# A change to a kernel

A Trainium2 kernel in raw Bass. Each change is traced through the code before it is run; then its result is given, and at the end why.

## The inputs

From the reference program:

~~~python
D_MODEL = 1024
BATCH = 1
SEQ = 128
DEPTH = 2
DEC_BATCH = 1
DEC_SEQ = 512
PAST_LEN = 128
GRID_W = 64
N_HEADS = 8
HEAD_K = 128
HEAD_V = 128
HK = N_HEADS * HEAD_K
HV = N_HEADS * HEAD_V
QKV_W = 2 * HK + HV
N_PROJ = QKV_W + HV + 4 * N_HEADS
CONV_K = 5
CHUNK = 64
POOL_WINDOWS = (2, 4, 8, 16)
N_POOL_GROUPS = 4
GC = D_MODEL // N_POOL_GROUPS
D_FF = 2816
N_EXPERTS = 8
TOP_K = 2
D_FF_E = 1408
N_DN = (DEPTH + 1) // 2
N_POOL = DEPTH // 2
N_DENSE = (DEPTH + 1) // 2
N_MOE = DEPTH // 2
ALPHA = (2.0 * DEPTH) ** 0.25
BETA_INIT = (8.0 * DEPTH) ** -0.25
EPS = 1e-6
kernel_name = 'hybrid_deltanet_pool_dit_step'
_drawn_inputs = setup_inputs
def setup_inputs(seed: int = 0) -> dict:
    key = jax.random.key(seed)
    ks = jax.random.split(key, 32)
    f32 = jnp.float32
    def nrm(k, shape, s):
        return jax.random.normal(k, shape, f32) * s
    dt = jnp.exp(jax.random.uniform(ks[12], (N_DN, 2, N_HEADS), f32, math.log(1e-3), math.log(1e-1)))
    return {
        'x_prompt': nrm(ks[0], (BATCH, SEQ, D_MODEL), 1.0),
        'x_sample': nrm(ks[1], (DEC_BATCH, DEC_SEQ, D_MODEL), 1.0),
        'state_dn': nrm(ks[2], (DEC_BATCH, N_DN, 2, N_HEADS, HEAD_K, HEAD_V), 0.1),
        'c': nrm(ks[3], (DEC_BATCH, D_MODEL), 1.0),
        'c_ctx': nrm(ks[4], (D_MODEL,), 1.0),
        'ada_w': nrm(ks[5], (DEPTH, D_MODEL, 6 * D_MODEL), 0.5 * D_MODEL ** -0.5),
        'ada_b': nrm(ks[6], (DEPTH, 6 * D_MODEL), 0.02),
        'ln_g': 1.0 + nrm(ks[7], (DEPTH, 2, D_MODEL), 0.02),
        'ln_b': nrm(ks[8], (DEPTH, 2, D_MODEL), 0.02),
        'dn_w_in': nrm(ks[9], (N_DN, D_MODEL, N_PROJ), D_MODEL ** -0.5),
        'dn_conv': nrm(ks[10], (N_DN, CONV_K, QKV_W), CONV_K ** -0.5),
        'dn_a_log': jnp.log(jax.random.uniform(ks[11], (N_DN, 2, N_HEADS), f32, 1.0, 16.0)),
        'dn_dt_bias': dt + jnp.log(-jnp.expm1(-dt)),
        'dn_norm_g': 1.0 + nrm(ks[13], (N_DN, HEAD_V), 0.02),
        'dn_w_out': nrm(ks[14], (N_DN, HV, D_MODEL), HV ** -0.5 * BETA_INIT),
        'pool_w': nrm(ks[15], (N_POOL, N_POOL_GROUPS, GC, GC), GC ** -0.5 * BETA_INIT),
        'pool_b': nrm(ks[16], (N_POOL, D_MODEL), 0.02),
        'pool_scale': 1.0 + nrm(ks[17], (N_POOL, D_MODEL), 0.02),
        'ffn_w_gu': nrm(ks[18], (N_DENSE, D_MODEL, 2 * D_FF), D_MODEL ** -0.5),
        'ffn_w_down': nrm(ks[19], (N_DENSE, D_FF, D_MODEL), D_FF ** -0.5 * BETA_INIT),
        'moe_router': nrm(ks[20], (N_MOE, D_MODEL, N_EXPERTS), D_MODEL ** -0.5),
        'moe_w_gu': nrm(ks[21], (N_MOE, N_EXPERTS, D_MODEL, 2 * D_FF_E), D_MODEL ** -0.5),
        'moe_w_down': nrm(ks[22], (N_MOE, N_EXPERTS, D_FF_E, D_MODEL), D_FF_E ** -0.5 * BETA_INIT),
    }
def setup_inputs(seed=0):
    import zlib
    import numpy as np
    out = dict(_drawn_inputs(seed))
    spreads = {}
    factors = {'state_dn': 8.0, 'dn_norm_g': 8.0, 'pool_b': 8.0, 'pool_scale': 8.0}
    for name, (base, spread) in spreads.items():
        noise = np.random.default_rng([zlib.crc32(name.encode()), seed]).standard_normal(out[name].shape)
        drawn = base * np.exp(spread * noise) if base else spread * noise
        out[name] = __import__('jax').numpy.asarray(drawn.astype(out[name].dtype))
    for name, factor in factors.items():
        out[name] = (out[name] * factor).astype(out[name].dtype)
    return out
~~~

## The kernel

This version passes the check below. Parts that the changes do not touch are left out, as marked.

~~~python
from contextlib import ExitStack
import numpy as np
import concourse.bass as bass
from concourse import mybir
F32 = mybir.dt.float32
F32R = mybir.dt.float32r
I32 = mybir.dt.int32
U32 = mybir.dt.uint32
ALU = mybir.AluOpType
ACT = mybir.ActivationFunctionType
AX = mybir.AxisListType
P = 128
D = 1024
KD = D // P
T = 5
NT = T * P
H = 8
# ... lines 18 to 22 left out
EPS = 1e-6
RING = 3
LEVELS = 7
SLOTS = 18
# ... lines 27 to 30 left out
CHUNKS = 4
# ... lines 32 to 93 left out
def backbone(nc, A, out_prompt, out_sample, out_state, mod_dram, xs_dram, ys_dram, xpark, combo_dram):
    with ExitStack() as ctx:
        def sb(name, shape, dt=F32):
            return ctx.enter_context(nc.sbuf_tensor(name, shape, dt))
# ... lines 98 to 106 left out
        x = sb("x", [P, T, D])
# ... lines 108 to 122 left out
        gates5 = sb("gates5", [P, 12, T, 16])
        ss = sb("ss", [P, 8, T])
        mhalf = sb("mhalf", [P, T])
# ... lines 126 to 131 stand in the diff
        ctx = ctx_all
        rt = sb("rt", [P, 12, T, 8])
        before = sb("before", [P, 3, T, 12])
        cnt = sb("cnt", [P, 4, 24])
        marks = sb("marks", [P, 8, T])
        tiles_before = sb("tiles_before", [P, 3, T + 4, 8])
        tbl = sb("tbl", [P, 2, 16], I32)
        pos = sb("pos", [P, 2, T], I32)
        gates2 = sb("gates2", [P, 2, T])
# ... lines 141 to 186 left out
        combo = flat[:, P:P + 15 * KD].rearrange("p (r i) -> p r i", i=KD)
# ... lines 188 to 190 left out
        sc2, sh2 = first_rows[:, 0:2, :], first_rows[:, 2:4, :]
        h_tile, ln0_g, ln0_b = second_rows[:, 0:2, :], second_rows[:, 2, :], second_rows[:, 3, :]
        ctx = ExitStack()
        end_rows = sb("end_rows", [P, KD, NT])
        norm_rows = sb("norm_rows", [P, KD, NT])
        sb("end_second", [P, T, D])
        yA = sb("yA", [P, T, D])
        yB = hrow
        def end_row(r):
            return end_rows[:, 2 * r:2 * r + 2, P:NT]
# ... lines 201 to 265 left out
        names = """consts_in x_in small_in once_ps cond_ready ada_ps ada_sb bias_in mod_out mod_zero
            slot_free modcol_ready xt_ps xt_ready xh_ready xl_ready z_ready gate_step gate_act q_k_v_ps conv_in conv_step
            silu_done tok_ps sq_done v_ready ss_ps chunk_high chunk_low_dve chunk_low_pool wm_step ss_done rn_step qkn head_ps qkT_ready
            gram_ps gram_sb gm_ready decay_ps ex_ready a_step w_step inv_init inv_swapped off_ready vt_ps vt_sb
            upd_x_ps upd_y_ps inv_upd r_ready kdec_ready u_ps wt_ps u_sb wt_sb s_read_ps s_add_ps vn_ready o_upd
# ... lines 271 to 277 stand in the diff
        slot_loaded = [[sem(f"slot_loaded{i}_{half}") for half in ("first", "second")] for i in range(RING)]
        ada_in = [sem(f"ada_in{i}") for i in range(RING)]
# ... lines 280 to 288 left out
        ring_of[0].base = 8 + CHUNKS * H + OUT_SLOTS
# ... lines 290 to 294 left out
        def col_bc(ap):
            return ap.to_broadcast([P, T, P])
        def mat_bc(m):
            return cmat(m, 1).to_broadcast([P, T, P])
        def halves(b):
            return slice(HB * b, HB * b + HB)
        def diag_bc(m, d):
            return cmat(m, 1)[:, :, halves(d)].to_broadcast([P, T, HB])
# ... lines 303 to 305 left out
        LB = AB0
# ... lines 307 to 320 left out
            return rn, rc
        def this_expert(eng, rn, rc):
# ... lines 323 to 328 stand in the diff
        @block.sync
        def _(sp):
            ring = Ring()
            sp.dma_start(cm[:, 0:POOL, :], A["consts"][:, 0:POOL, :]).then_inc(S["consts_in"], 16)
            sp.dma_start(condr[0:8, :], A["c_ctx"].rearrange("(k p) -> k p", p=P)).then_inc(S["small_in"], 16)
            sp.dma_start(condr[8:16, :], A["c"][0].rearrange("(k p) -> k p", p=P)).then_inc(S["small_in"], 16)
            sp.dma_start(convr[:, :], A["dn_conv"][0].rearrange("j (c p) -> (j c) p", p=P)).then_inc(S["small_in"], 16)
            def quarters(dst, src):
                n, w = dst.shape[1] // 2, dst.shape[2] // 2
                if n:
                    return [(dst[:, 0:n, :], src[:, 0:n, :]), (dst[:, n:2 * n, :], src[:, n:2 * n, :])]
                return [(dst[:, :, 0:w], src[:, :, 0:w]), (dst[:, :, w:2 * w], src[:, :, w:2 * w])]
            def fill(k, parts, i=0, per=0, l=None):
# ... lines 342 to 347 left out
                for half, pieces in enumerate(parts(ring.slot(k))):
                    if l is not None:
                        sp.wait_ge(slot_split[half], k + 1 + i * per + 36 * l)
                    for dst, src in pieces:
                        sp.dma_start(dst, src).then_inc(slot_loaded[ring.slot(k)][half], 16)
# ... lines 353 to 365 left out
            sp.dma_start(x[:, 0, :], A["x_prompt"][0]).then_inc(S["x_in"], 16)
            sp.dma_start(x[:, 1:T, :], A["x_sample"][0].rearrange("(t p) d -> p t d", p=P)).then_inc(S["x_in"], 16)
# ... lines 368 to 370 left out
            sp.dma_start(cmd[:, :, :], A["consts"][:, N_CONST:, :]).then_inc(S["consts_in"], 16)
            sp.dma_start(wab[:, :, :], A["dn_w_in"][0].rearrange("(k p) n -> p k n", p=P)[:, :, 4096:4128]).then_inc(S["small_in"], 16)
            sp.dma_start(rw[:, :, :], A["moe_router"][0].rearrange("(k p) n -> p k n", p=P)).then_inc(S["small_in"], 16)
            sp.dma_start(dtb[:, :], A["dn_dt_bias"][0].rearrange("d h -> (d h)").partition_broadcast(P)).then_inc(S["small_in"], 16)
            sp.dma_start(alog[:, :], A["dn_a_log"][0].rearrange("d h -> (d h)").partition_broadcast(P)).then_inc(S["small_in"], 16)
            sp.dma_start(ngcol[:, :], A["dn_norm_g"][0].rearrange("(p o) -> p o", o=1)).then_inc(S["small_in"], 16)
# ... lines 377 to 394 left out
            def out_load(k, half, n, h):
                s = out_ring.slot(k)
                for dst, src in quarters(wring[:, s, 2 * half:2 * half + 2, :],
                                         A["dn_w_out"][0].rearrange("(k p) n -> p k n", p=P)[:, h:h + 2, 512 * n:512 * n + 512]):
                    sp.dma_start(dst, src).then_inc(slot_loaded[s][half], 16)
# ... lines 400 to 408 left out
            for hd in range(H):
                for b, ahead in enumerate((2, 3, None, 4, 5)):
# ... lines 411 to 415 left out
                    elif ahead and q < CHUNKS * H + RING:
                        k = q - CHUNKS * H
                        sp.wait_ge(S["slot_free"], 2 * (KD + CHUNKS * H + k + 1))
# ... lines 419 to 424 left out
            sp.dma_start(cm[:, POOL:N_CONST, :], A["consts"][:, POOL:N_CONST, :]).then_inc(S["consts_in"], 16)
            sp.dma_start(x[:, 0, :], A["x_prompt"][0]).then_inc(S["x_in"], 16)
            sp.dma_start(x[:, 1:T, :], A["x_sample"][0].rearrange("(t p) d -> p t d", p=P)).then_inc(S["x_in"], 16)
            for half in range(2):
                out_skip(3, half)
            sp.wait_ge(S["slot_free"], 2 * RING + 2 * (KD + CHUNKS * H) + 4)
# ... lines 431 to 433 left out
            ring.base += CHUNKS * H + OUT_SLOTS
            def zero_rows(e, k):
                some = xs_dram[bass.ds((18 * e + k) * 64, 64), :].rearrange("r (c a d) -> (r c) a d", c=2, d=256)
                sp.dma_start(some, zeros[:, :].rearrange("p (o d) -> p o d", o=1).to_broadcast([P, 2, 256]))\
# ... lines 438 to 452 left out
                    n, a = (k - 12) // 3, (k - 12) % 3
                    fill(k, cols512(down_w, 4 * a, 4 if a < 2 else 3, 512 * n), e, 18, l)
            wd = A["ffn_w_down"][0].rearrange("(e f) d -> e f d", f=FE)
# ... lines 456 to 461 stand in the diff
                    expert_fill(0, e, k, gu0, wd[e], (e * FE, e * FE + 2 * FE))
                    zero_rows(e, k)
                    if e == 0 and k == 3:
                        sp.wait_ge(S["mod_out"], 32 * 5)
                        for r in range(2):
                            sp.dma_start(raw[:, 5 * r:5 * r + 5, :], mod_dram[1, r, 0:5 * D].rearrange("(w p i) -> p w i", w=5, p=P))\
                                .then_inc(S["raw_in"], 16)
                        for i, src in enumerate((A["ln_g"][0, 1], A["ln_b"][0, 1], A["ln_g"][1, 0], A["ln_b"][1, 0],
# ... lines 470 to 477 stand in the diff
            ring.base += 36
            sp.wait_ge(F[0]["gu_ps"], 12 * T)
            sp.wait_ge(S["raw_in"], 16 * 9)
            for i in range(5):
                row_load(rows[:, i, :], combo_dram[i], "mid_rows_in")
            for r in range(2):
                row_load(gs_rows[:, r, :], combo_dram[GS + r], "gs_in")
            sp.wait_ge(F[0]["hT_ps"], 12 * T)
            for r in range(2):
                sp.dma_start(pool_bias[r], combo_dram[BIAS + r:BIAS + r + 1, :]).then_inc(S["pool_bias_in"], 16)
            row_load(g2_mod[0], combo_dram[G2], "h2_rows_in")
            row_load(b2_mod[0], combo_dram[B2], "h2_rows_in")
            wp = A["pool_w"][0].rearrange("g (k p) n -> p (g k) n", p=P)
# ... lines 491 to 493 left out
            for k in range(2):
                for half, pieces in enumerate(parts(ring.slot(k))):
                    for split in slot_split:
                        sp.wait_ge(split, 37 + k)
                    for dst, src in pieces:
                        sp.dma_start(dst, src).then_inc(slot_loaded[ring.slot(k)][half], 16)
# ... lines 500 to 511 left out
            for t in range(T):
                sp.dma_start(xpark[t * P:(t + 1) * P, :], x[:, t, :]).then_inc(S["x_parked"], 16)
# ... lines 514 to 521 left out
            for r, src in enumerate((mod_dram[1, 0, 5 * D:6 * D], mod_dram[1, 1, 5 * D:6 * D], A["ln_g"][1, 1], A["ln_b"][1, 1])):
                sp.dma_start(end_row(r), src.partition_broadcast(P).rearrange("p (a n) -> p a n", a=2)).then_inc(S["end_rows"], 16)
# ... lines 524 to 533 left out
            sp.wait_ge(S["x_parked"], 16 * T)
            sp.dma_start(x[:, :, :], xpark.rearrange("(t p) d -> p t d", p=P)).then_inc(S["x_back"], 16)
            for t in range(T):
                sp.wait_ge(S["end_out"], 2 * t + 2)
# ... lines 538 to 540 left out
        def _(pe):
# ... lines 542 to 754 left out
            def inversion(h):
                nx = h + 1 < H
# ... lines 757 to 819 left out
            def scan(h):
                nx = h + 1 < H
# ... lines 822 to 906 left out
                pe.wait_ge(S["h_tiles"], 2 * t + 2)
# ... lines 908 to 1135 left out
        def _(pool):
# ... lines 1137 to 1162 left out
            def o_scale(h):
                pool.wait_ge(S["sso_done"], 2 * h + 2)
                pool.tensor_tensor(ss[:, 7, :], ss[:, 6, :], mhalf[:, :], ALU.pow).then_inc(S["rno_step"], 1)
# ... lines 1166 to 1209 left out
            for h in range(H):
                for n in range(2):
                    off_mask(h, n)
                if h:
                    o_scale(h - 1)
# ... lines 1215 to 1231 left out
                    off_mask(h, n)
                if h + 1 < H:
                    gate_masks(h + 1)
# ... lines 1235 to 1252 stand in the diff
            pool.memset(cnt[:, 0, 16:24], 1.0)
            for i in range(T):
                ins = pool.memset(marks[:, :, i], P * i + 0.5 if i else -0.5)
            ins.then_inc(S["pool_const"], 1)
            for t in range(T):
                pool.wait_ge(S["ln_step"], T + 2 * t + 2)
                pool.tensor_scalar(rstd[:, 0, t:t + 1], lnmv[:, t, 1:2], EPS, None, ALU.add).then_inc(S["ln_rstd"], 1)
                pool.wait_ge(S["ln_rstd"], 2 * t + 1)
                pool.tensor_tensor(rstd[:, 1, t:t + 1], rstd[:, 0, t:t + 1], mhalf[:, 0:1], ALU.pow).then_inc(S["ln_rstd"], 1)
# ... lines 1262 to 1272 left out
            def root(t, stats, done):
                pool.wait_ge(S["ln_step"], stats)
                pool.tensor_scalar(rstd[:, 0, t:t + 1], lnmv[:, t, 1:2], EPS, None, ALU.add).then_inc(S["ln_rstd"], 1)
                pool.wait_ge(S["ln_rstd"], done - 1)
                pool.tensor_tensor(rstd[:, 1, t:t + 1], rstd[:, 0, t:t + 1], mhalf[:, 0:1], ALU.pow).then_inc(S["ln_rstd"], 1)
# ... lines 1278 to 1289 left out
            total = pool.value_load(tbl[0:1, 1, 8:9], min_val=8, max_val=SLOTS - 1)
# ... lines 1291 to 1296 left out
            for t in range(T):
                for i, dst in enumerate((yA, yB)):
                    pool.indirect_dma_start(dst[:, t, :], None, ys_dram[:, :],
# ... lines 1300 to 1307 stand in the diff
        def _(act):
            act.sem_inc(S["oT_ready"], 1)
# ... lines 1310 to 1318 left out
            def load_bias(g):
                layer, c0 = MOD_GROUPS[g]
                for r in range(2):
                    act.dma_start(mod_rows(g, r), A["ada_b"][layer][c0:c0 + 2048].rearrange("(j n) -> j n", n=512))\
                        .then_inc(S["bias_in"], 16)
            def store_mod(g):
                layer, c0 = MOD_GROUPS[g]
                act.wait_ge(S["ada_sb"], 1 + last_burst(g))
                for r in range(2):
                    act.dma_start(mod_dram[layer, r, c0:c0 + 2048].rearrange("(j n) -> j n", n=512), mod_rows(g, r))\
                        .then_inc(S["mod_out"], 16)
# ... lines 1330 to 1332 left out
            def x_high(t):
                act.wait_ge(S["xt_ready"], t + 1)
                act.wait_ge(S["xt_upper"], t + 1)
                act.activation(xh[:, :, t * P:(t + 1) * P], xT[:, :, t * P:(t + 1) * P], ACT.Copy).then_inc(S["xh_ready"], 1)
            def chunk_high(q):
# ... lines 1338 to 1342 left out
                act.activation(chunk_hi(q)[:, :, :], chunk_of(wring, q), ACT.Copy).then_inc(S["chunk_high"], 1)
            act.wait_ge(S["modcol_ready"], 1)
            for t in range(T):
                r = 1 if t else 0
                act.wait_ge(S["xt_ps"], t + 1)
                for k in range(KD // 2, KD):
                    ins = act.activation(xT[:, k, t * P:(t + 1) * P], PP[t % 4][:, k * P:(k + 1) * P], ACT.Identity,
                                         scale=modcol[:, 1, r, k:k + 1], bias=modcol[:, 0, r, k:k + 1])
# ... lines 1351 to 1357 left out
            act.activation(gates5[:, SPA, :, :], gates5[:, SPA, :, :], ACT.Exp, scale=-1.0).then_inc(S["gate_act"], 1)
            act.activation(gates5[:, TMP, :, :], gates5[:, AB0, :, :], ACT.Exp, scale=-1.0).then_inc(S["gate_act"], 1)
            act.activation(alog[:, :], alog[:, :], ACT.Exp).then_inc(S["gate_act"], 1)
            act.wait_ge(S["gate_act"], 1)
            act.activation(gates5[:, SPB, :, :], gates5[:, SPA, :, :], ACT.Ln, bias=1.0).then_inc(S["gate_act"], 1)
            act.wait_ge(S["gate_step"], 8)
            act.activation(gates5[:, LB, :, :], gates5[:, TMP, :, :], ACT.Ln).then_inc(S["gate_act"], 1)
            def conv_input(h, pos):
                act.wait_ge(S["q_k_v_ps"], CHUNKS * h + pos + 1)
# ... lines 1367 to 1374 left out
                act.activation(cbuf[:, c, 6 + HALF:6 + NT], bank(b1)[:, 0:HALF], ACT.Copy).then_inc(S["conv_in"], 1)
            def z_silu(h):
                act.wait_ge(S["q_k_v_ps"], CHUNKS * h + 4)
                if h >= 5:
                    act.wait_ge(S["mod_out"], 32 * (2 if h == 5 else 3))
# ... lines 1380 to 1386 left out
            def k_squares(h):
# ... lines 1388 to 1390 left out
                act.activation(sq[:, 0:NT], PP[2][:, 0:NT], ACT.Square).then_inc(S["sq_done"], 1)
            def q_squares(h):
                act.wait_ge(S["silu_done"], 3 * h + 2)
                act.wait_ge(S["ss_done"], 2 * h + 1)
                act.activation(sq, cv_of(0, h), ACT.Square).then_inc(S["sq_done"], 1)
            def k_columns(h):
# ... lines 1397 to 1399 left out
                act.activation(kT, PP[2][:, 0:NT], ACT.Copy).then_inc(S["qkT_ready"], 1)
            def grams(h, i):
# ... lines 1402 to 1407 left out
                act.activation(qk if i else kk, PP[3 - i][:, 0:NT], ACT.Copy).then_inc(S["gram_sb"], 1)
            def decay_a(h, d):
# ... lines 1410 to 1412 left out
                for t in range(T):
                    cols = slice(t * P, (t + 1) * P)
                    ins = act.activation(ex[:, EXA[d], cols], PP[3 - d][:, cols], ACT.Exp,
                                         bias=gates5[:, LB, t, h + 8 * d:h + 8 * d + 1])
# ... lines 1417 to 1420 left out
            def v_tokens(h):
# ... lines 1422 to 1424 left out
                act.activation(vv, PP[3][:, 0:NT], ACT.Copy).then_inc(S["v_ready"], 1)
            def vt_copy(h, n):
# ... lines 1427 to 1429 left out
                act.activation(vt[rows_of, d, :], PP[d][rows_of, 0:NC], ACT.Copy).then_inc(S["vt_sb"], 1)
            def out_square(h):
                act.wait_ge(S["o_upd"], 18 * (h + 1))
                if h + 1 < H:
                    act.wait_ge(S["gram_ps"], 2 * (h + 2))
                act.activation(sqo, oacc, ACT.Square).then_inc(S["sqo_done"], 1)
            def inversion(h):
                nx = h + 1 < H
                if h:
                    act.wait_ge(S["s_read_ps"], 8 * h)
# ... lines 1440 to 1445 stand in the diff
                    conv_input(h + 1, 0)
                vt_copy(h, 4)
# ... lines 1448 to 1450 left out
                if nx:
                    chunk_high(CHUNKS * (h + 1) + 2)
                vt_copy(h, 8)
                vt_copy(h, 9)
                if nx:
# ... lines 1456 to 1458 left out
                if nx:
                    chunk_high(CHUNKS * (h + 1) + 3)
# ... lines 1461 to 1464 left out
                if h + 2 < H:
                    chunk_high(CHUNKS * (h + 2))
                if nx:
                    z_silu(h + 1)
# ... lines 1469 to 1474 stand in the diff
                    k_squares(h + 1)
                for d in range(2):
                    act.wait_ge(S["u_ps"], h * 2 + (d + 1))
                    act.activation(u_all(d), PP[d][:, 0:NT], ACT.Copy).then_inc(S["u_sb"], 1)
                for d in range(2):
                    act.wait_ge(S["wt_ps"], h * 2 + (d + 1))
                    act.activation(wT(d), PP[d][:, 0:NT], ACT.Copy).then_inc(S["wt_sb"], 1)
                for d in range(2):
                    act.wait_ge(S["s_add_ps"], h * 10 + (d + 1))
                    act.wait_ge(S["state_out"], h * 32 + 1)
                    act.activation(state_new[:, d, :], bank(2 * d + 1)[:, 0:P], ACT.Copy).then_inc(S["sp_ready"], 1)
# ... lines 1486 to 1488 left out
                if nx:
# ... lines 1490 to 1537 left out
            def ffn(l):
# ... lines 1539 to 1619 left out
                else:
# ... lines 1621 to 1625 left out
                    for t in range(1, T):
                        with act.If(n0 > t):
                            if t == 1:
                                act.wait_ge(S["xs_scattered"], 160)
                                act.wait_ge(S["x_parked"], 16 * T)
# ... lines 1631 to 1633 left out
                def expert(e, n, c):
                    n2 = T
                    for j in range(6):
                        high_after(4 * j, e, c, n)
                        if l and j == 1:
                            act.wait_ge(S["xs_scattered"], 160)
                            act.wait_ge(S["x_parked"], 16 * T)
# ... lines 1641 to 1676 left out
            for t in range(T):
# ... lines 1678 to 1680 left out
                act.activation(pT[:, t % 2, :], PP[t % 2][:, :], ACT.Copy).then_inc(S["poolT_sb"], 1)
            def first_high(k, s):
                act.wait_ge(slot_loaded[ring_of[1].slot(k)][s], ring_of[1].loaded(k))
                act.activation(whi[:, 2 * k + s, :, :], wring[:, ring_of[1].slot(k), 2 * s:2 * s + 2, :], ACT.Copy)\
# ... lines 1685 to 1687 left out
            for t in range(T):
# ... lines 1689 to 1692 left out
                act.activation(hcol[:, :, t * P:(t + 1) * P], PP[t % 2][:, :].rearrange("p (k t) -> p k t", k=KD), ACT.Copy)\
                    .then_inc(S["hcol_ready"], 1)
            act.wait_ge(S["once_ps"], 6 + T - 1)
            act.activation(lgT[:, 0:512], PP[3][0:8, 0:512], ACT.Copy).then_inc(S["hcol_ready"], 1)
            act.wait_ge(S["hcol_ps"], T + 1)
            act.activation(iota, bank(4)[:, 0:P], ACT.Copy).then_inc(S["hcol_ready"], 1)
            act.wait_ge(S["once_ps"], 6 + T)
            act.activation(lgT[:, 512:NT], PP[3][0:8, 512:NT], ACT.Copy).then_inc(S["hcol_ready"], 1)
# ... lines 1701 to 1709 stand in the diff
            dve.tensor_copy(convw[:, :, :].rearrange("p j c -> p (j c)"), PP[3][:, 512:632]).then_inc(S["mod_zero"], 1)
            dve.memset(xinvT[:, :, :, :], 0.0)
            dve.memset(cs[:, :, :], 0.0).then_inc(S["mod_zero"], 1)
# ... lines 1713 to 1724 left out
                dve.tensor_tensor(mod_acc(g), mod_acc(g), out, ALU.add).then_inc(S["ada_sb"], 1)
# ... lines 1726 to 1746 left out
            for t in range(T):
                cols = slice(t * P, (t + 1) * P)
                dve.wait_ge(S["xh_ready"], t + 1)
                dve.tensor_tensor(xl[:, :, cols], xT[:, :, cols], xh[:, :, cols].bitcast(F32), ALU.subtract).then_inc(S["xl_ready"], 1)
# ... lines 1751 to 1791 left out
            def k_sums(h):
# ... lines 1793 to 1795 left out
                dve.tensor_scalar(ss[:, 0, :], ss[:, 1, :], EPS, None, ALU.add).then_inc(S["ss_done"], 1)
            def q_sums(h):
                dve.wait_ge(S["ss_ps"], h + 1)
                dve.tensor_scalar(ss[:, 2 + h % 2, :], PP[2][:, 500:505], EPS, EPS * P, ALU.add, ALU.mult).then_inc(S["ss_done"], 1)
# ... lines 1800 to 1831 left out
            def update(h, n):
# ... lines 1833 to 1840 left out
                if n < 10:
                    dve.tensor_tensor(invT[:, d, :], invT[:, d, :], PP[d][:, 0:NC], ALU.subtract).then_inc(S["inv_upd"], 1)
# ... lines 1843 to 1851 left out
                if n < 12:
                    dve.wait_ge(S["upd_y_ps"], h * 10 + (n - 1))
                    dve.tensor_tensor(inv[:, d, :], inv[:, d, :], PP[2 + d][:, 0:NC], ALU.subtract).then_inc(S["inv_upd"], 1)
# ... lines 1855 to 1861 left out
            def out_gated(h):
                dve.wait_ge(S["rno_step"], h + 1)
                dve.tensor_tensor(per_tile(oacc), per_tile(oacc), col_bc(ss[:, 7, :].rearrange("p (t o) -> p t o", o=1)), ALU.mult)\
                    .then_inc(S["og_step"], 1)
            def out_columns(h):
                dve.wait_ge(S["ogT_ps"], h + 1)
                dve.wait_ge(S["z_ready"], h + 1)
                for cols, src in ((slice(0, 512), bank(1)), (slice(512, NT), bank(3)[:, 0:P])):
                    ins = dve.scalar_tensor_tensor(oT[:, h, cols], src, ngcol[:, 0:1], oT[:, h, cols], ALU.mult, ALU.mult)
# ... lines 1871 to 1880 stand in the diff
                mod_add(BURSTS * h)
                swapped_start(h)
# ... lines 1883 to 1886 left out
                if nx:
                    chunk_low(CHUNKS * (h + 1) + 1)
# ... lines 1889 to 1898 left out
                if nx:
                    chunk_low(CHUNKS * (h + 1) + 2)
# ... lines 1901 to 1916 left out
            def scan(h):
                nx = h + 1 < H
# ... lines 1919 to 1923 left out
                for k in range(T):
                    for d in range(2):
                        t = k if d == 0 or k == 0 else T - k
                        tt = slice(t * P, (t + 1) * P)
                        if k:
# ... lines 1929 to 1935 left out
                            else:
                                dve.wait_ge(S["o_upd"], h * 18 + n_o)
                                ins = dve.scalar_tensor_tensor(oacc[:, tt], bank(2 * d)[:, P:2 * P], eg, oacc[:, tt],
                                                               ALU.mult, ALU.add)
                            ins.then_inc(S["o_upd"], 1)
# ... lines 1941 to 1945 left out
                    for d in range(2):
# ... lines 1947 to 1963 left out
                        else:
                            dve.wait_ge(S["o_upd"], h * 18 + n_o)
                            ins = dve.tensor_tensor(oacc[:, tt], oacc[:, tt], bank(2 * d + 1)[:, P:2 * P], ALU.add)
                        ins.then_inc(S["o_upd"], 1)
                        n_o += 1
                    if nx and k == 0:
                        conv(h + 1, 2, 2, 5)
                assert n_o == 18
            for part in range(3):
                conv(0, part, 0, 5)
                if part < 2:
                    chunk_low(part + 2)
# ... lines 1976 to 1988 left out
            def rstep(ins):
                res_n[0] += 1
# ... lines 1991 to 2003 stand in the diff
                dve.wait_ge(S["res_ps"], T * n + t + 1)
                v = rstep(dve.tensor_tensor(tmp, bank(out_bank(n, t)), g1_rows[1 if t else 0][:, cols], ALU.mult))
# ... lines 2006 to 2008 left out
                dve.bn_stats(lnst[:, t, n, :], x[:, t, cols]).then_inc(S["ln_step"], 1)
            def h_row(t):
# ... lines 2011 to 2017 stand in the diff
                dve.wait_ge(S["h_tiles"], 2 * t + 1)
# ... lines 2019 to 2024 stand in the diff
            def add_y(e, a, t):
                b = t if a == 0 or t > 1 else 5 + t
# ... lines 2027 to 2037 left out
            def y_stats(t, a):
                dve.wait_ge(S["ffn_res"], (2 + a) * T + t + 1)
                dve.bn_stats(lnst[:, t, a, :], x[:, t, 512 * a:512 * a + 512]).then_inc(S["ln_step"], 1)
            def mid_rows():
                def pair(w):
                    return raw[:, w:w + 6:5, :]
                def both(r):
                    return raw[:, r:r + 1, :].to_broadcast([P, 2, KD])
                dve.wait_ge(S["raw_in"], 16 * 8)
                dve.scalar_tensor_tensor(combo[:, G1:G1 + 2, :], pair(1), 1.0, both(10), ALU.add, ALU.mult).then_inc(S["combo_step"], 1)
                dve.scalar_tensor_tensor(combo[:, B1:B1 + 2, :], pair(1), 1.0, both(11), ALU.add, ALU.mult).then_inc(S["combo_step"], 1)
                dve.scalar_tensor_tensor(combo[:, G2:G2 + 2, :], pair(4), 1.0, both(12), ALU.add, ALU.mult).then_inc(S["combo_step"], 1)
                dve.scalar_tensor_tensor(combo[:, B2:B2 + 2, :], pair(4), 1.0, both(13), ALU.add, ALU.mult).then_inc(S["combo_step"], 1)
# ... lines 2051 to 2061 stand in the diff
            for t in range(T):
                residual0(0, t)
            def ffn(l):
                f = F[l]
                ring_v = ring_of[l]
                def low(k, e):
# ... lines 2068 to 2070 left out
                    dve.tensor_tensor(wlo[:, hs, :, 0:w], wring[:, ring_v.slot(k), 0:2, 0:w],
                                      whi[:, hs, :, 0:w].bitcast(F32), ALU.subtract).then_inc(slot_split[0], 1)
                def xs_low(i, t, g, b):
                    dve.wait_ge(f["xTh_ready"], 2 * (i + t) + (g + 2))
                    dst = (slice(None), slice(4 * g, 4 * g + 4), slice(t * P, (t + 1) * P))
                    dve.tensor_tensor(xTl[dst], bank(b).rearrange("p (k t) -> p k t", k=4), xTh[dst].bitcast(F32),
                                      ALU.subtract).then_inc(f["xTl_ready"], 1)
                def h_low(q0, n, j):
                    nk = 2 if j < 5 else 1
                    with dve.Fori(0, n) as t:
                        dve.wait_ge(f["hTh_ready"], q0 + t + 2)
                        dve.tensor_tensor(hTl[:, 2 * j:2 * j + nk, bass.ds(t * P, P)],
                                          bank(7)[:, 0:nk * P].rearrange("p (k t) -> p k t", k=nk),
                                          hTh[:, 2 * j:2 * j + nk, bass.ds(t * P, P)].bitcast(F32), ALU.subtract)\
# ... lines 2085 to 2098 left out
                if l == 0:
                    for t in range(T + 2):
                        if t < T:
                            residual0(1, t)
                            dve.wait_ge(S["ln_step"], T + 2 * t + 1)
                            dve.bn_aggr(lnmv[:, t, :], lnst[:, t, :, :].rearrange("p a b -> p (a b)")).then_inc(S["ln_step"], 1)
# ... lines 2105 to 2183 left out
            def pool_residual(t):
                xt = x[:, t, :]
# ... lines 2186 to 2309 left out
            for i, m in enumerate((m1, m2)):
                rts(dve.tensor_tensor(gates2[:, i, :], m.rearrange("p t o -> p (t o)"), rt[:, SUM, :, 4], ALU.mult))
# ... lines 2312 to 2316 left out
            for t in range(T):
                xt = folded(x[:, t, :])
                dve.scalar_tensor_tensor(xt, xt, lnmv[:, t, 0:1], norm_row(0), ALU.subtract, ALU.mult).then_inc(S["x2_step"], 1)
                dve.wait_ge(S["x2_step"], 2 * T + 2 * t + 1)
# ... lines 2321 to 2327 stand in the diff
                    dve.wait_ge(S["end_rows"], 64)
# ... lines 2329 to 2344 stand in the diff
            for t in range(1, T):
                end_residual(t)
                end_norm(t - 1)
            end_norm(T - 1)
_INS = ["x_prompt", "x_sample", "state_dn", "c", "c_ctx", "ada_w", "ada_b", "ln_g", "ln_b", "dn_w_in", "dn_conv",
        "dn_a_log", "dn_dt_bias", "dn_norm_g", "dn_w_out", "pool_w", "pool_b", "pool_scale", "ffn_w_gu",
        "ffn_w_down", "moe_router", "moe_w_gu", "moe_w_down"]
def kernel(**inputs):
# ... lines 2353 to 2356 left out
    arrays, A = {}, {}
    for name in _INS:
        arrays[f"in_{name}"] = _np.ascontiguousarray(inputs[name])
        A[name] = nc.dram_tensor(f"in_{name}", arrays[f"in_{name}"].shape, F32, kind="ExternalInput").ap()
    arrays["in_consts"] = shape_constants()
    A["consts"] = nc.dram_tensor("in_consts", arrays["in_consts"].shape, F32, kind="ExternalInput").ap()
    outs = [nc.dram_tensor(n, s, F32, kind="ExternalOutput").ap()
# ... lines 2364 to 2370 stand in the diff
~~~

## The check

Each version is built for the chip and then run in the instruction-level simulator with its race detector on. The run must end, and the outputs must be finite and agree with the reference within bounds. A version can fail by a data race, a semaphore race, a deadlock, NaN or inf, wrong values, a read of memory that it has not written, or a refusal by the build. The simulator fills memory that was never written with NaN and refuses most reads of bytes that still belong to an earlier tile.

## Change 1, to the kernel above

~~~diff
--- before.py
+++ after.py
@@ -126,6 +126,8 @@
         lnst = sb("lnst", [P, T, 2, 6])
         lnmv = sb("lnmv", [P, T, 2])
         rstd = sb("rstd", [P, 2, T])
+        ln0_raw = sb("ln0_raw", [P, 6, KD])
+        ln0_combo = sb("ln0_combo", [P, 4, KD])
         ctx = ExitStack()
         late_mod = sb("late_mod", [P, 2, 512])
         ctx.close()
@@ -271,7 +273,7 @@
             s_upd sp_ready state_in state_out sqo_done sso_done rno_step og_step ogT_ps oT_ready res_ps res_step
             ln_step ln_rstd poolT_ps poolT_sb pool_ps route_step route_act final_out pool_const
             xt_upper xs_zero slot_hi hrow_ready xs_scattered x_parked x_back hcol_ps hcol_ready tbl_ready y_in
-            end_rows end_scaled end_res end_out g1_in ln0_rows_in g2_in h_mod h_tiles
+            end_rows end_act end_res end_out g1_in ln0_rows_in g2_in ln0_in h_tiles
             ln0_x ffn_res ksum raw_in combo_step mid_rows_in gs_in pool_bias_in h2_rows_in
             a2_in pw_scaled x2_step """.split()
         S = {n: sem(n) for n in names}
@@ -323,6 +325,10 @@
             return (eng.snap(rn).with_bounds(min_val=1, max_val=T), eng.snap(rc).with_bounds(min_val=0, max_val=SLOTS))
         def next_count(eng, e):
             return eng.value_load(tbl[0:1, 0, bass.ds(e + 1, 1)], min_val=1, max_val=T)
+        def end_scaled(t):
+            return t + 1 if t < 2 else 2 * t
+        def end_squared(t):
+            return 2 * t + 3 if t < T - 1 else 2 * T
         def next_expert(eng, rn, rc, n, n2):
             eng.reg_add(rc, rc, n)
             eng.reg_mov(rn, n2)
@@ -456,6 +462,9 @@
             gu0, gu1 = A["ffn_w_gu"][0], A["moe_w_gu"][0]
             def row_load(dst, src, signal):
                 sp.dma_start(dst, src.partition_broadcast(P)).then_inc(S[signal], 16)
+            sp.wait_ge(S["og_step"], H)
+            row_load(ln0_g, A["ln_g"][0, 0], "ln0_in")
+            row_load(ln0_b, A["ln_b"][0, 0], "ln0_in")
             sp.wait_ge(S["pool_const"], 3)
             for e in range(2):
                 for k in range(18):
@@ -470,8 +479,8 @@
                                                  A["pool_b"][0], A["pool_scale"][0])):
                             sp.dma_start(raw[:, 10 + i, :], src.rearrange("(p i) -> p i", p=P)).then_inc(S["raw_in"], 16)
                 if e == 0:
-                    sp.wait_ge(S["combo_step"], 11)
-                    sp.dma_start(combo_dram.rearrange("r (p i) -> p r i", p=P), combo).then_inc(S["raw_in"], 16)
+                    sp.wait_ge(S["combo_step"], 3 + 11)
+                    sp.dma_start(combo_dram[0:15, :].rearrange("r (p i) -> p r i", p=P), combo).then_inc(S["raw_in"], 16)
                     sp.wait_ge(S["ln0_x"], 2 * T)
                     for r in range(2):
                         row_load(g2_rows[r].rearrange("p a n -> p (a n)"), mod_dram[0, r, 5 * D:6 * D], "g2_in")
@@ -1235,18 +1244,20 @@
                     k_scale(h + 1)
                 if h + 2 < H:
                     chunk_low(CHUNKS * (h + 2))
-            o_scale(H - 1)
             def row_load(dst, src, signal):
                 pool.dma_start(dst, src.partition_broadcast(P)).then_inc(S[signal], 16)
-            pool.wait_ge(S["mod_out"], 32 * 5)
-            pool.wait_ge(S["og_step"], H)
+            pool.wait_ge(S["q_k_v_ps"], CHUNKS * H)
+            pool.wait_ge(S["ln0_in"], 80)
+            for r in range(2):
+                row_load(sc2[:, r, :], combo_dram[15 + r], "ln0_rows_in")
+            pool.wait_ge(S["o_upd"], 18 * (H - 1) + 16)
             for r in range(2):
                 row_load(g1_rows[r], mod_dram[0, r, 2 * D:3 * D], "g1_in")
-            row_load(ln0_g, A["ln_g"][0, 0], "ln0_rows_in")
-            row_load(ln0_b, A["ln_b"][0, 0], "ln0_rows_in")
             for r in range(2):
-                row_load(sc2[:, r, :], mod_dram[0, r, 4 * D:5 * D], "ln0_rows_in")
-                row_load(sh2[:, r, :], mod_dram[0, r, 3 * D:4 * D], "ln0_rows_in")
+                row_load(sh2[:, r, :], combo_dram[17 + r], "ln0_rows_in")
+            o_scale(H - 1)
+            pool.wait_ge(S["og_step"], H)
+            pool.wait_ge(S["mod_out"], 32 * 5)
             pool.memset(before[:, :, :, :], 0.0)
             pool.memset(tiles_before[:, :, :, :], 0.0)
             pool.memset(cnt[:, :, 0:8], 0.0)
@@ -1300,8 +1311,8 @@
                                             bass.IndirectOffsetOnAxis(ap=pos[:, i, t:t + 1].bitcast(U32), axis=0))\
                         .then_inc(yg_in[t], 16)
             for t in range(T):
-                pool.wait_ge(S["ln_step"], 9 * T + 3 * t + 3)
-                pool.tensor_scalar(rstd[:, 0, t:t + 1], lnmv[:, t, 1:2], EPS, None, ALU.add).then_inc(S["ln_rstd"], 1)
+                pool.wait_ge(S["end_act"], end_squared(t))
+                pool.tensor_scalar(rstd[:, 0, t:t + 1], lnst[:, t, 1, 0:1], 1.0 / D, EPS, ALU.mult, ALU.add).then_inc(S["ln_rstd"], 1)
                 pool.wait_ge(S["ln_rstd"], 6 * T + 2 * t + 1)
                 pool.tensor_tensor(rstd[:, 1, t:t + 1], rstd[:, 0, t:t + 1], mhalf[:, 0:1], ALU.pow).then_inc(S["ln_rstd"], 1)
         @block.scalar
@@ -1440,6 +1451,9 @@
                     act.wait_ge(S["s_upd"], 6 * h)
                 for d in range(2):
                     act.dma_start(state[:, d, :], A["state_dn"][0, 0, d, h]).then_inc(S["state_in"], 16)
+                if not nx:
+                    act.wait_ge(S["combo_step"], 3)
+                    act.dma_start(combo_dram[15:19, :].rearrange("r (p i) -> p r i", p=P), ln0_combo[:, :, :]).then_inc(S["ln0_in"], 16)
                 vt_copy(h, 2)
                 vt_copy(h, 3)
                 if nx:
@@ -1469,6 +1483,13 @@
                 for g in range(1, 6):
                     if out_head(g) == h:
                         store_mod(g)
+                if h == 5:
+                    act.wait_ge(S["mod_out"], 96)
+                    for i, c in enumerate((4, 3)):
+                        act.dma_start(ln0_raw[:, 2 * i:2 * i + 2, :],
+                                      mod_dram[0, :, c * D:(c + 1) * D].rearrange("r (p i) -> p r i", p=P)).then_inc(S["ln0_in"], 16)
+                    for i, src in enumerate((A["ln_g"][0, 0], A["ln_b"][0, 0])):
+                        act.dma_start(ln0_raw[:, 4 + i, :], src.rearrange("(p i) -> p i", p=P)).then_inc(S["ln0_in"], 16)
             def scan(h):
                 nx = h + 1 < H
                 if nx:
@@ -1701,9 +1722,16 @@
             act.wait_ge(S["route_step"], 2)
             act.activation(rt[:, 0, :, :], rt[:, 0, :, :], ACT.Exp).then_inc(S["route_act"], 1)
             ffn(1)
+            def square_sum(t):
+                act.wait_ge(S["ln_step"], 9 * T + t + 1)
+                act.activation(yA[:, t, :], x[:, t, :], ACT.Square, bias=lnmv[:, t, 1:2], accum_out=lnst[:, t, 1, 0:1])\
+                    .then_inc(S["end_act"], 1)
             for t in range(T):
                 act.wait_ge(yg_in[t], 32)
-                act.activation(yA[:, t, :], yA[:, t, :], ACT.Copy, scale=gates2[:, 0, t:t + 1]).then_inc(S["end_scaled"], 1)
+                act.activation(yA[:, t, :], yA[:, t, :], ACT.Copy, scale=gates2[:, 0, t:t + 1]).then_inc(S["end_act"], 1)
+                if t:
+                    square_sum(t - 1)
+            square_sum(T - 1)
         @block.vector
         def _(dve):
             dve.wait_ge(S["once_ps"], 2)
@@ -1871,10 +1899,21 @@
                 ins.then_inc(S["oT_ready"], 1)
             def mod_add(b):
                 add_mod(b + 1, bank(1 + 2 * (b % 2)))
+            def ln0_rows():
+                def both(i):
+                    return ln0_raw[:, 4 + i:5 + i, :].to_broadcast([P, 2, KD])
+                dve.wait_ge(S["ln0_in"], 64)
+                for i in range(2):
+                    dve.scalar_tensor_tensor(ln0_combo[:, 2 * i:2 * i + 2, :], ln0_raw[:, 0:2, :], 1.0, both(i), ALU.add, ALU.mult)\
+                        .then_inc(S["combo_step"], 1)
+                dve.wait_ge(S["combo_step"], 2)
+                dve.tensor_tensor(ln0_combo[:, 2:4, :], ln0_combo[:, 2:4, :], ln0_raw[:, 2:4, :], ALU.add).then_inc(S["combo_step"], 1)
             def inversion(h):
                 nx = h + 1 < H
                 if h:
                     out_sums(h - 1)
+                if not nx:
+                    ln0_rows()
                 weights(h, 0)
                 weights(h, 1)
                 q_sums(h)
@@ -1991,13 +2030,6 @@
                 ins.then_inc(S["res_step"], 1)
                 return res_n[0]
             dve.wait_ge(S["x_in"], 64)
-            dve.wait_ge(S["ln0_rows_in"], 96)
-            for r in range(2):
-                part = h_tile[:, r, :]
-                dve.scalar_tensor_tensor(part, sc2[:, r, :], 1.0, ln0_b, ALU.add, ALU.mult).then_inc(S["h_mod"], 1)
-                dve.scalar_tensor_tensor(sc2[:, r, :], sc2[:, r, :], 1.0, ln0_g, ALU.add, ALU.mult).then_inc(S["h_mod"], 1)
-                dve.wait_ge(S["h_mod"], 3 * r + 1)
-                dve.tensor_tensor(sh2[:, r, :], sh2[:, r, :], part, ALU.add).then_inc(S["h_mod"], 1)
             def residual0(n, t):
                 cols = slice(512 * n, 512 * n + 512)
                 tmp = res1 if t % 2 else res0
@@ -2011,7 +2043,7 @@
                 h, r = h_tile[:, t % 2, :], 1 if t else 0
                 dve.wait_ge(S["ln_rstd"], 2 * t + 2)
                 if t == 0:
-                    dve.wait_ge(S["h_mod"], 6)
+                    dve.wait_ge(S["ln0_rows_in"], 64)
                 elif t >= 2:
                     dve.wait_ge(F[0]["xsT_ps"], 2 * (t - 1))
                 dve.scalar_tensor_tensor(h, x[:, t, :], lnmv[:, t, 0:1], sc2[:, r, :], ALU.subtract, ALU.mult).then_inc(S["h_tiles"], 1)
@@ -2019,6 +2051,8 @@
                 dve.scalar_tensor_tensor(h, h, rstd[:, 1, t:t + 1], sh2[:, r, :], ALU.mult, ALU.add).then_inc(S["h_tiles"], 1)
             def x_normal(t):
                 xt = x[:, t, :]
+                if t == 0:
+                    dve.wait_ge(S["ln0_in"], 112)
                 dve.scalar_tensor_tensor(xt, xt, lnmv[:, t, 0:1], ln0_g, ALU.subtract, ALU.mult).then_inc(S["ln0_x"], 1)
                 dve.wait_ge(S["ln0_x"], 2 * t + 1)
                 dve.scalar_tensor_tensor(xt, xt, rstd[:, 1, t:t + 1], ln0_b, ALU.mult, ALU.add).then_inc(S["ln0_x"], 1)
@@ -2051,11 +2085,11 @@
                 dve.tensor_tensor(combo[:, GS:GS + 2, :], pair(2), both(15), ALU.mult).then_inc(S["combo_step"], 1)
                 dve.tensor_scalar(combo[:, AG, :], raw[:, 10, :], ALPHA, None, ALU.mult).then_inc(S["combo_step"], 1)
                 dve.tensor_scalar(combo[:, AG2:AG2 + 2, :], raw[:, 12:14, :], ALPHA, None, ALU.mult).then_inc(S["combo_step"], 1)
-                dve.wait_ge(S["combo_step"], 7)
+                dve.wait_ge(S["combo_step"], 3 + 7)
                 dve.tensor_tensor(combo[:, B1:B1 + 2, :], combo[:, B1:B1 + 2, :], pair(0), ALU.add).then_inc(S["combo_step"], 1)
                 dve.tensor_tensor(combo[:, B2:B2 + 2, :], combo[:, B2:B2 + 2, :], pair(3), ALU.add).then_inc(S["combo_step"], 1)
                 dve.tensor_tensor(combo[:, BIAS:BIAS + 2, :], combo[:, GS:GS + 2, :], both(14), ALU.mult).then_inc(S["combo_step"], 1)
-                dve.wait_ge(S["combo_step"], 10)
+                dve.wait_ge(S["combo_step"], 3 + 10)
                 dve.scalar_tensor_tensor(combo[:, BIAS:BIAS + 2, :], both(11), ALPHA, combo[:, BIAS:BIAS + 2, :], ALU.mult, ALU.add)\
                     .then_inc(S["combo_step"], 1)
             dve.wait_ge(S["g1_in"], 32)
@@ -2321,7 +2355,7 @@
                 dve.scalar_tensor_tensor(xt, xt, rstd[:, 1, t:t + 1], norm_row(1), ALU.mult, ALU.add).then_inc(S["x2_step"], 1)
             def end_residual(t):
                 y, xt = yA[:, t, :], x[:, t, :]
-                dve.wait_ge(S["end_scaled"], t + 1)
+                dve.wait_ge(S["end_act"], end_scaled(t))
                 dve.scalar_tensor_tensor(y, yB[:, t, :], gates2[:, 1, t:t + 1], y, ALU.mult, ALU.add).then_inc(S["end_res"], 1)
                 dve.wait_ge(S["end_res"], 3 * t + 1)
                 if t == 0:
@@ -2329,16 +2363,13 @@
                     dve.wait_ge(S["x2_step"], 4 * T)
                 dve.tensor_tensor(folded(y), folded(y), end_row(1 if t else 0), ALU.mult).then_inc(S["end_res"], 1)
                 dve.wait_ge(S["end_res"], 3 * t + 2)
-                dve.tensor_tensor(xt, xt, y, ALU.add).then_inc(S["end_res"], 1)
+                dve.scalar_tensor_tensor(xt, xt, 1.0, y, ALU.mult, ALU.add, accum_out=lnst[:, t, 0, 0:1]).then_inc(S["end_res"], 1)
                 dve.wait_ge(S["end_res"], 3 * t + 3)
-                for a in range(2):
-                    dve.bn_stats(lnst[:, t, a, :], x[:, t, 512 * a:512 * a + 512]).then_inc(S["ln_step"], 1)
-                dve.wait_ge(S["ln_step"], 9 * T + 3 * t + 2)
-                dve.bn_aggr(lnmv[:, t, :], lnst[:, t, :, :].rearrange("p a b -> p (a b)")).then_inc(S["ln_step"], 1)
+                dve.tensor_scalar(lnmv[:, t, 1:2], lnst[:, t, 0, 0:1], -1.0 / D, None, ALU.mult).then_inc(S["ln_step"], 1)
             def end_norm(t):
                 xt = folded(x[:, t, :])
                 dve.wait_ge(S["ln_rstd"], 6 * T + 2 * t + 2)
-                dve.scalar_tensor_tensor(xt, xt, lnmv[:, t, 0:1], end_row(2), ALU.subtract, ALU.mult).then_inc(S["end_out"], 1)
+                dve.scalar_tensor_tensor(xt, xt, lnmv[:, t, 1:2], end_row(2), ALU.add, ALU.mult).then_inc(S["end_out"], 1)
                 dve.wait_ge(S["end_out"], 2 * t + 1)
                 dve.scalar_tensor_tensor(xt, xt, rstd[:, 1, t:t + 1], end_row(3), ALU.mult, ALU.add).then_inc(S["end_out"], 1)
             end_residual(0)
@@ -2364,7 +2395,7 @@
             for n, s in (("y_prompt", (1, P, D)), ("y_sample", (1, 4 * P, D)), ("new_state", (1, 1, 2, H, P, P)))]
     scratch = [nc.dram_tensor(n, s, F32, kind="Internal").ap()
                for n, s in (("mod_rows", (2, 2, 6 * D)), ("expert_in", (SLOTS * P, D)),
-                            ("expert_out", (SLOTS * P, D)), ("x_parked", (NT, D)), ("mid_rows", (15, D)))]
+                            ("expert_out", (SLOTS * P, D)), ("x_parked", (NT, D)), ("mid_rows", (19, D)))]
     backbone(nc, A, *outs, *scratch)
     r = _run(nc, [arrays], core_ids=[0]).results[0]
     return r["y_prompt"], r["y_sample"], r["new_state"]
~~~

### Trace

1. The diff, hunk by hunk.
- Allocation: `ln0_raw` [P,6,8] and `ln0_combo` [P,4,8], 192 + 128 bytes per partition, before `late_mod`.
- Names: `end_scaled` becomes `end_act`, `h_mod` becomes `ln0_in`.
- Helpers `end_scaled(t)`, `end_squared(t)`.
- SP: waits `og_step` ≥ 8, loads `ln0_g`, `ln0_b` on `ln0_in`.
- SP: `combo_step` wait 14; `combo_dram[0:15]`.
- Pool: sc2/sh2 from `combo_dram` rows 15 to 18; `g1_rows` loads earlier; `o_scale(H-1)` moved after them.
- Pool tail: variance from `lnst[:, t, 1, 0:1]`.
- ACT: store of `ln0_combo` in `inversion(7)`; loads of `ln0_raw` at h = 5; `square_sum`.
- DVE: `ln0_rows()` in `inversion(7)`; the h_mod block removed; waits changed; `combo_step` constants +3; end residual and norm reworked.
- `mid_rows` scratch grows to 19 rows.

2. `ln0_in` counting. ACT at h = 5: two mod loads and two gain/bias loads, 4 × 16 = 64. DVE waits 64. ACT at h = 7 stores, reaching 80; the pool waits 80. SP adds 32 for `ln0_g`, `ln0_b`, reaching 112; DVE `x_normal(0)` waits 112. Can SP's increments meet the 64 or 80 wait? SP waits `og_step` ≥ 8, which is `out_gated(7)` on DVE, after `rno_step` ≥ 8, which is `o_scale(7)`. In pool order `o_scale(7)` follows the wait of 80. So SP's loads come after 80, and the waits stay distinct. The store of 80 needs `combo_step` ≥ 3, which follows 64. Clean.

3. The cycle question: the pool waits 80 before `o_scale(7)`. Does 80 need anything from the pool later? ACT's store sits in `inversion(7)` after the `s_upd`/`s_read_ps` waits, and waits `combo_step` ≥ 3 from DVE's `ln0_rows()`, early in `inversion(7)` after `out_sums(6)`. `out_sums(6)` needs squares of head 6, issued by ACT in some place not printed. Is ACT's `out_square(6)` issued before ACT's wait on `combo_step`? Lines 1440 to 1445 stand partly in the diff: `act.wait_ge(S["s_upd"], 6 * h)`, then state loads; `out_square` is called somewhere left out. `out_square(h)` waits `o_upd` 18(h+1) and, for h+1 < H, `gram_ps` 2(h+2), the grams of head h+1. So `out_square(6)` waits grams of head 7, which come in scan(6) or early inversion(7). The calls are unseen. DVE calls `out_sums(h - 1)` before `weights(h, 0)`, and ACT's `vt_copy(h, 2)` depends on PE products of the inversion that need DVE's `swapped_start` after `out_sums`. ACT therefore already had to issue `out_square(6)` before `vt_copy(7, 2)`, or at some point before it. If the call lay between the store and `vt_copy(7,2)`, trouble would come, but the diff context shows the store immediately followed by `vt_copy(h, 2)`. So the square stands before the store, or else the passing code would already lock, since ACT's `vt_copy` would wait on work after `out_sums`. Closed, given that `vt_copy(h, n)` waits on products of head h as its name `vt_ps` suggests.

4. `ln0_rows` arithmetic. `ln0_raw` rows 0:2 are c = 4, scale for r = 0, 1; rows 2:4 are c = 3, shift; row 4 is g, row 5 is b. combo 0:2 = (1+sc)·g; combo 2:4 = (1+sc)·b, then + shift after `combo_step` ≥ 2. The wait at 2 covers both. The old block gave sc2 = (1+sc)g and sh2 + (1+sc)b. Same. Layout (p i): element p·8+i at [p, i], and the store `(p i) -> p r i` mirrors it. Operand shapes are [P,2,8] with a broadcast; two SBUF inputs start at partition 0. Legal.

5. Does `mod_dram` hold columns 3·1024 to 5·1024 of layer 0 by h = 5? ACT waits `mod_out` ≥ 96 after the `store_mod` of heads ≤ 5. `z_silu(h)` waits `mod_out` 32·2 at h = 5 and 32·3 later, so stores run 32 per group, and pool waited 32·5 for all of groups 1 to 5. Three groups of 2048 columns in order cover layer 0's 2D to 6D+ (group 0 is separate: `range(1, 6)`, and 2 layers × 3 groups = 6 groups in all). If group 0 is columns 0:2048 of layer 0 and needs no store, groups 1 and 2 are 2048:4096 and 4096:6144 of layer 0. Columns 3072 to 5120 need groups 1 and 2, so 64 suffices; 96 is three groups. Is the third stored by the end of inversion(5), else ACT waits on its own future? `out_head` is left out, as is `MOD_GROUPS`. Evidence: `z_silu(h)` at h ≥ 6 waits 32·3, and `z_silu(h + 1)` in `inversion(5)` is z_silu(6), called in program order before this loop of `store_mod`. So ACT in passing code already waits 96 before this very point. Hence groups 1 to 3 were stored in earlier heads and the new wait is met. Can a later increment meet 96 instead? Groups 4 and 5 issued by h = 5 would be on the same counter; if a fourth group was issued at h = 5 in the loop just before, 16·k partial completions might fill a count of 96 while an earlier one is open. But z_silu(6) already waited 96 before the h = 5 stores, so the earlier three are complete.

6. Space and lifetime of the new buffers: 320 bytes per partition, allocated before the `late_mod` overlay; `late_mod` and later names overlay one region. No total can be formed.

7. Pool: sc2 loads after `q_k_v_ps` ≥ 32 and `ln0_in` ≥ 80. sc2 = `first_rows[:, 0:2]`, sh2 = `first_rows[:, 2:4]`. Where does `first_rows` live? Lines 141 to 190 are left out. The waits tell: sc2 waits for PE's projections of the last head (buffers read by projections: xh, xl or chunk copies), sh2 and g1 wait for `o_upd` ≥ 18·7 + 16 = 142, nearly the end of scan(7). `o_upd` 142 leaves two DVE updates. What could overlay? `ln0_g, ln0_b` in `second_rows` still wait `og_step` ≥ 8, now on SP. `o_upd` count 16 of 18: the passing code waited `og_step` 8, which ordered everything before `out_gated(7)`. The new wait is earlier, and buffers such as `kdec`, last read by PE in scan(7)'s final step, could be the victims. With 142 met, the update order at the last k = 4: for d, `o_upd` by state read, then by vn read. Per head, steps: 2 per k for k≥1 with state (8 or 10) plus 2 per k of intra; total 18 = 4·2 + 5·2. The last two (17, 18) are the intra additions of k = 4, d = 0, 1, each depending on PE products with qk-weighted `a` and `vn`. At 142 these two may be in flight, reading whatever holds the masked gram and vn; which bytes those share with `first_rows` is left out. Projection inputs like xT/xh are done at `q_k_v_ps` 32, but low parts xl too. Not decidable from print.

8. `g1_in`: DVE waits 32 as before. `ln0_rows_in`: 4 × 16 = 64, the DVE wait is 64. The old count was 96. Matches. `h_tile` was formerly scratch for `part`; now first written in the h_row step, after `og_step`. DVE itself runs `out_gated(7)` earlier, but `h_row(0)` overwriting bytes PE reads? `ln_step`-dependent `h_row(0)` comes after residuals, which wait `res_ps`, PE's output projection after all scans. Closed. SP now loads `ln0_g` and `ln0_b` after `og_step`, the same guard the pool had.

9. Does SP's new wait block something earlier required? `og_step` 8 needs the head loop's loads, issued earlier on SP's queue. Later loads include the out-projection chunks, already issued before (`out_skip`, `slot_free` waits). The `slot_free` wait before it needs PE's out-projection work, which needs `oT_ready` of earlier heads and `o_upd` ≥ 142, not `og_step` 8. No cycle. The `pool_const` wait follows; pool's later memsets need `mod_out` 160 and `og_step`. Fine.

10. Does the deferred `o_scale` affect any other pool partner? `o_upd` ≥ 142 needs DVE and PE to run scan(7), which needs pool masks issued earlier in the loop. Then `sso_done` ≥ 16. `mod_out` ≥ 160 moved last but before the memsets; `g1_rows` reads `mod_dram[0, r, 2D:3D]` now without it. Are these stored? Group 1 (2048:4096) completed before `ln0_in` could reach 64, since ACT waited 96 first. The pool's wait of 80 carries that order. Closed.

11. `combo_step`: three increments by `ln0_rows`, then mid_rows's. Waits 2, 3, then 10, 13, 14 (12 increments: G1,B1,G2,B2,GS,AG,AG2 = 7, then 3, then 1 = 11; plus 3 = 14). Matches. `combo_dram[0:15]` and rows 15:19 are disjoint; `[19, D]` fits. Other reads use row indices below 15.

12. End tail. ACT order: scale 0 (1), scale 1 (2), square 0 (3), scale 2 (4), square 1 (5), scale 3 (6), square 2 (7), scale 4 (8), square 3 (9), square 4 (10). `end_scaled`: 1, 2, 4, 6, 8. `end_squared(t)`: 3, 5, 7, 9, 10. Both match, all increments from ACT's in-order queue.
Dependencies: square 0 waits `ln_step` ≥ 9T+1 = 46, from DVE end_residual(0), which needs end_act 1. DVE order: residual 0, residual 1 (needs 2), norm 0 (rstd from square 0 = 3), residual 2 (needs 4). ACT issues square 0 after scale 1, before scale 2. No cycle.

13. `ln_step` base 45: formerly 9T + 3t + 1, so the base is 9T and the old t = 0 first increment was 46. Now one per t. Square writes `yA[:, t]`: last readers are DVE's sum of x and y for t, complete before `ln_step` 45+t+1 via `end_res` 3t+3 and DVE order. It overwrites yA[:, t] after scale and the residual. Fine. `lnst[:, t, 0, 0:1]` is written by accum_out then read after `end_res` 3t+3, signalled by that instruction. `lnst[:, t, 1, 0:1]` was last read by bn_aggr earlier; pool reads it after `end_act`.

14. Values: `lnmv[:,t,1]` = -sum/D. Square computes (x - mean)², accumulated. Pool: /D + EPS, pow mhalf. Norm: (x + (-mean))·g. Old `lnmv[:, t, 0]` unneeded. Rewriting `lnmv[:,t,1]` before end: its prior reader, pool's third round rstd for t, precedes x2_step, which DVE waited to 4T. `norm` pass reads column 0 only. Pool rewrites `rstd[:, 0, t]` after its wait on `end_act`, which follows DVE's waits on the third round's `ln_rstd`; the `ln_rstd` base 6T is kept. Does ACT's accumulator start at zero? ScalarE's accumulator output adds the fp32 results along the free dim, by the Trainium skill's table page; nothing carries. DVE `accum_out` on `scalar_tensor_tensor` with op1 = add sums the results only if the builder so defines it; the skill does not say. Such a reduction by the second operator (add) or by sum agrees here.

15. Race of square's x read with end_norm(t): norm waits `ln_rstd` from pool, after `end_act` for square t. Ordered. Output DMA as before. `end_scaled` as a semaphore name: only the two shown uses exist in the diff.

16. Weighing. All printed counts close. The riskiest new access is the pool's `g1_rows` and `sh2` load at `o_upd` ≥ 142, whose victims are in unprinted lines; a race there is the leading failure. The split of sc2 and sh2 under two different waits fits a map drawn by hand, the first under `q_k_v_ps` and the second under `pool.wait_ge(S["o_upd"], 18 * (H - 1) + 16)`. The forecast is a pass with that doubt.

Verdict before the run: it passes the check (chance of passing: 70 in 100).

### Result

The version passed the check. It also gave the right result on a Trainium2 chip.

## Why change 1 passed

A near version failed with a data race:

~~~text
RaceCondition: Single-core race (core 0)
READ(late_mod) without proper synchronization with prior op WRITE(ln0_raw) that updates ln0_in to 16, but this READ only waited on ln0_in >= 0. The prior op is SDMA packets on HWDGE queue of Activation (qActDynamicHW) engines 0,1,2,3,4,5,6,7,8,9,10,11,12,13,14,15 (#40 on engine 0).
Prior Instruction I-17079 : ACT DMACopy wait:S[mod_out]>=96 out=[dt.float32@ln0_raw_set:[[48, 128], [8, 2], [1, 8]]] in=[dt.float32@mod_rows_set+4096:[[8, 128], [6144, 2], [1, 8]]] queue=qActDynamicHW mode=Copy oob_is_err=True cce_op=AluOpType.bypass single_packet=False ant_dge_precooked=True  update:S[ln0_in]+=16
[cut]
~~~

From that version to this one:

~~~diff
--- before.py
+++ after.py
@@ -127,10 +127,10 @@
         lnmv = sb("lnmv", [P, T, 2])
         rstd = sb("rstd", [P, 2, T])
+        ln0_raw = sb("ln0_raw", [P, 6, KD])
+        ln0_combo = sb("ln0_combo", [P, 4, KD])
         ctx = ExitStack()
         late_mod = sb("late_mod", [P, 2, 512])
         ctx.close()
         ctx = ctx_all
-        ln0_raw = sb("ln0_raw", [P, 6, KD])
-        ln0_combo = sb("ln0_combo", [P, 4, KD])
         rt = sb("rt", [P, 12, T, 8])
         before = sb("before", [P, 3, T, 12])
@@ -463,4 +463,7 @@
             def row_load(dst, src, signal):
                 sp.dma_start(dst, src.partition_broadcast(P)).then_inc(S[signal], 16)
+            sp.wait_ge(S["og_step"], H)
+            row_load(ln0_g, A["ln_g"][0, 0], "ln0_in")
+            row_load(ln0_b, A["ln_b"][0, 0], "ln0_in")
             sp.wait_ge(S["pool_const"], 3)
             for e in range(2):
@@ -1255,6 +1258,4 @@
             o_scale(H - 1)
             pool.wait_ge(S["og_step"], H)
-            row_load(ln0_g, A["ln_g"][0, 0], "ln0_in")
-            row_load(ln0_b, A["ln_b"][0, 0], "ln0_in")
             pool.wait_ge(S["mod_out"], 32 * 5)
             pool.memset(before[:, :, :, :], 0.0)
~~~

The easiest break is where the new buffers lie. `late_mod = sb("late_mod", [P, 2, 512])` is followed by `ctx.close()`, so names allocated afterwards may take its 4096 bytes per partition while its readers still run. `ln0_raw` is written early, at `if h == 5:`, by ACT DMAs behind only `act.wait_ge(S["mod_out"], 96)`; nothing printed orders that write against a use of `late_mod`.

This version allocates `ln0_raw` and `ln0_combo` before `late_mod` opens, so the 320 new bytes are its neighbours and share none with it.

The near version allocated both after `ctx.close()`. Its message names the pair of buffers: READ(late_mod) against WRITE(ln0_raw), the write being I-17079, whose input offset 4096 is the c = 4 scale load; the read had waited only for `ln0_in >= 0`. The reading instruction is cut off; likely it belongs to the later modulation groups. Moving the `ln0_g` and `ln0_b` loads to SP does not touch this pair.

The rule comes from the code's allocation scope and the message: bytes released by a closed scope need each old access and new write that conflict to be ordered, here by a wait. The near version on a chip: not run.

The trace in hindsight. The forecast was right. The deciding fact is in step 6, "allocated before the `late_mod` overlay", which is true, but it was stated without asking who still uses `late_mod` at h = 5; step 16 ranked the `g1_rows` and `sh2` loads as riskiest instead.

Step 11 is false in "12 increments": 7 + 3 + 1 is 11, and with the 3 of `ln0_rows` makes the 14 that SP waits for.

Steps 3, 5, 7 and 9 rest on left-out lines: where `out_square` is called, `out_head` and `MOD_GROUPS`, what `first_rows` shares bytes with, and `out_skip`. The pass settles in the simulator the doubt of step 7 over `o_upd` at 142, and that no deadlock of steps 3 and 9 arises.

To carry over. When a change adds a buffer near a scope that is opened and closed for reuse, check on which side of the close it is allocated and whether its first write is ordered after the last use of the buffer whose bytes it may take.
